# A change to a kernel

A Trainium2 kernel in raw Bass. Each change is traced through the code before it is run; then its result is given, and at the end why.

## The inputs

From the reference program:

~~~python
D_MODEL = 1024
BATCH = 1
SEQ = 128
DEPTH = 2
DEC_BATCH = 1
DEC_SEQ = 512
PAST_LEN = 128
GRID_W = 64
HEAD_DIM = 64
MLA_HEADS = 6
MLA_Q_LORA = 256
MLA_KV_LORA = 128
MLA_NOPE = 64
MLA_ROPE = 32
MLA_V = 64
NA_HEADS = 4
NA_WIN_ROWS = 8
NA_WIN_COLS = 16
GQA_HEADS = 6
GQA_KV_HEADS = 2
MIX_W = MLA_HEADS * MLA_V + NA_HEADS * HEAD_DIM + GQA_HEADS * HEAD_DIM
D_FF = -(-8 * D_MODEL // (3 * 256)) * 256
ROPE_THETA = 10000.0
Q_BLOCK = 128
EPS = 1e-6
NEG_INF = -1e30
OFF_CKV = MLA_Q_LORA
OFF_KROPE = OFF_CKV + MLA_KV_LORA
OFF_NA = OFF_KROPE + MLA_ROPE
OFF_GQA = OFF_NA + 3 * NA_HEADS * HEAD_DIM
OFF_GK = OFF_GQA + GQA_HEADS * HEAD_DIM
OFF_GV = OFF_GK + GQA_KV_HEADS * HEAD_DIM
IN_COLS = OFF_GV + GQA_KV_HEADS * HEAD_DIM
kernel_name = 'hybrid_mla_natten_gqa_diffusion_step'
~~~

The reference program's inputs, by name, type and shape:

~~~text
x_prompt: float32 [1, 128, 1024]
x_sample: float32 [1, 512, 1024]
cache_mla_ckv: float32 [1, 2, 128, 128]
cache_mla_krope: float32 [1, 2, 128, 32]
cache_na_k: float32 [1, 2, 128, 4, 64]
cache_na_v: float32 [1, 2, 128, 4, 64]
cache_gqa_k: float32 [1, 2, 128, 2, 64]
cache_gqa_v: float32 [1, 2, 128, 2, 64]
c: float32 [1, 1024]
c_ctx: float32 [1024]
w_ada: float32 [2, 1024, 6144]
b_ada: float32 [2, 6144]
norm_mix_g: float32 [2, 1024]
norm_ffn_g: float32 [2, 1024]
w_in: float32 [2, 1024, 1824]
mla_q_norm_g: float32 [2, 256]
mla_kv_norm_g: float32 [2, 128]
w_q_up: float32 [2, 256, 576]
w_kv_up: float32 [2, 128, 768]
na_rpb: float32 [2, 4, 15, 31]
gqa_q_norm_g: float32 [2, 64]
gqa_k_norm_g: float32 [2, 64]
w_out: float32 [2, 1024, 1024]
w_gate: float32 [2, 1024, 2816]
w_up: float32 [2, 1024, 2816]
w_down: float32 [2, 2816, 1024]
final_norm_g: float32 [1024]
~~~

## The kernel

This version passes the check below. Parts that the changes do not touch are left out, as marked.

~~~python
from contextlib import ExitStack
import concourse.bass as bass
from concourse import mybir
F32 = mybir.dt.float32
F32R = mybir.dt.float32r
ALU = mybir.AluOpType
ACT = mybir.ActivationFunctionType
AX = mybir.AxisListType
P = 128
DM = 1024
KD = DM // P
LAT, CTX, T = 512, 128, 640
HALF = T // 2
NT = T // P
# ... lines 15 to 17 left out
OFF_CKV, OFF_KR, OFF_G = 256, 384, 416
G_K = OFF_G + 384
G_V = OFF_G + 512
# ... lines 21 to 23 left out
G_CHUNKS = 4
IC = 6
ICW = IN_COLS // IC
QW = 576
# ... lines 28 to 40 left out
KEYS = 768
# ... lines 42 to 44 left out
HEADS = [("na", h) for h in range(4)] + [("mla", h) for h in range(6)] + [("gqa", h) for h in range(6)]
# ... lines 46 to 58 left out
def key_slot(g):
    kind, h = HEADS[g]
    return (h // 3, h % 3 == 0) if kind == "gqa" else (g % 2, True)
def prep_steps(g):
    kind, h = HEADS[g]
    if kind == "mla":
        s = [("Qa", g), ("Ka", g), ("QKb", g)]
        if h < 2:
            s.append(("Kpe", g))
        return s
    return [("Ka", g), ("Qa", g), ("Qb", g)] if key_slot(g)[1] else [("Qa", g), ("Qb", g)]
def schedule():
    def before_bank7(g):
        steps = [("BM", g)] if HEADS[g][0] == "na" else []
        return steps + [("C", g)]
    slots = 5 * NH + 7
    extra = [[] for _ in range(2 * slots)]
    def spread(steps, first, count):
        for n, st in enumerate(steps):
            extra[2 * first + n * 2 * count // len(steps)].append(st)
    for g in range(NH):
        at = [0, 5, 7, 8] if g % 2 else [0, 2, 4, 6, 8, 9]
        turns = []
        if g + 1 < NH:
            extra[10 * g] += before_bank7(g + 1)
            turns += [("M",) + s for s in prep_steps(g + 1)]
        if g % 2 == 0:
            if HEADS[g][0] == "mla":
                turns += [("M", "Va", g), ("M", "Vb", g)]
            else:
# ... lines 89 to 103 stand in the diff
    trans = []
    for g in range(NH):
        trans += [("T", g, m) for m in range(5)]
    for n in range(slots):
        if n < 5 * NH:
            order.append(("S", n // 5, n % 5))
# ... lines 110 to 113 left out
        if prompt:
            order.append(("TP", k // 10 - 1))
        order += extra[2 * n]
        if 0 <= k < len(trans):
            order.append(trans[k])
        if prompt:
            order.append(("OF", k // 10 - 1))
        order += extra[2 * n + 1]
# ... lines 122 to 131 left out
LATE_G = 3
# ... lines 133 to 144 left out
def build(nc, a, out):
    ctx = ExitStack()
    with ctx:
        def sem(name):
            return ctx.enter_context(nc.semaphore(name))
        def sb(name, shape, dt=F32, scope=ctx):
            return scope.enter_context(nc.sbuf_tensor(name, shape, dt))
# ... lines 152 to 154 left out
        still = sb("still", [P, 512], F32R, s0)
        s0.close()
        ada_w = sb("ada_w", [P, 2, DM])
        mod = sb("mod", [P, DEPTH, NADA, 2])
        coef = sb("coef", [P, 2, KD, 2])
        rstd = sb("rstd", [P, T])
# ... lines 161 to 167 stand in the diff
        qn_g = sb("qn_g", [P, DEPTH, 2])
        kv_g = sb("kv_g", [P, P])
        g8 = sb("g8", [P, 512])
        rope = sb("rope", [P, 4, 2, 96])
        mask = sb("mask", [P, NA_COLS // ROWS])
# ... lines 173 to 219 left out
        qm = sb("qm", [P, NT, QW])
# ... lines 221 to 234 left out
        K = sb("K", [P, 2, 2, KEYS], F32R)
# ... lines 236 to 240 left out
        ztmp = sb("ztmp", [P, 512])
# ... lines 242 to 271 left out
        wi_ready = sem("wi_ready")
        z_ps = sem("z_ps")
        z_done = sem("z_done")
# ... lines 275 to 285 left out
        cT_ready = sem("cT_ready")
# ... lines 287 to 289 left out
        qm_done = sem("qm_done")
        q_roped = sem("q_roped")
        g_norm = sem("g_norm")
        g_roped = sem("g_roped")
        kv_out = sem("kv_out")
# ... lines 295 to 300 stand in the diff
        misc_ps = sem("misc_ps")
        misc_hi = sem("misc_hi")
        misc_done = sem("misc_done")
        kc_hi = sem("kc_hi")
        v_hi = sem("v_hi")
# ... lines 306 to 337 left out
        pool_own = sem("pool_own")
# ... lines 339 to 342 left out
        passed_po = sem("passed_po")
        y_out = sem("y_out")
        XD = KD + FB * KD
        def settled(eng, passed):
            eng.sem_inc(passed, 1)
# ... lines 348 to 351 left out
        def v_sources(g, q):
# ... lines 353 to 355 left out
            for slot in range(2):
                c0 = NA_V + 64 * (h + slot) if kind == "na" else G_V + 64 * ((h + slot) // 3)
                cc = 64 * (h + slot) if kind == "na" else 64 * ((h + slot) // 3)
                cache = vc_na if kind == "na" else vc_g
                d0 = 128 * slot
                res.append((V[:, pair % 2, q, 0:NT, d0:d0 + 64], z[:, 0:NT, c0:c0 + 64], V[:, pair % 2, 0, 0:NT, d0:d0 + 64]))
                res.append((V[:, pair % 2, q, 5, d0:d0 + 64], cache[:, cc:cc + 64], V[:, pair % 2, 0, 5, d0:d0 + 64]))
# ... lines 363 to 399 left out
        def norm_unit(po, l, u):
# ... lines 401 to 404 left out
            elif kind == "na":
# ... lines 406 to 408 left out
            po.wait_ge(rinv_ready, l * UNITS + u + 1)
            po.tensor_scalar(t, t, rinv[:, u:u + 1], 1.0, ALU.mult, ALU.mult).then_inc(p_ready, 1)
        @block.sync
        def _(sp):
# ... lines 413 to 419 left out
            def wi_load(l, c):
                if c >= 2:
                    sp.wait_ge(wi_ready, l * IC + c - 1)
                sp.dma_start(wi_raw[:, c % 2], a["w_in"][l, :, c * ICW:(c + 1) * ICW]
                             .rearrange("(k p) n -> p k n", p=P)).then_inc(wi_in[c % 2], 16)
            for l in range(DEPTH):
                if l == 0:
                    sp.dma_start(silu_c[:], a["cond"].unsqueeze(0).broadcast_to([P, 2, DM])).then_inc(cond_in, 16)
# ... lines 428 to 451 left out
                for c in range(1, IC):
                    if c + 1 < IC:
# ... lines 454 to 462 left out
                sp.wait_ge(z_done, l * IC * NT + IC * NT)
                window(sp, l, 0)
                for name, c0, w in (("o_kr", OFF_KR, 32), ("o_nak", NA_K, 256), ("o_nav", NA_V, 256), ("o_gv", G_V, P)):
                    sp.dma_start(out[name][l], z[:, tile, c0:c0 + w]).then_inc(kv_out, 16)
                sp.wait_ge(c_norm, l * NT + NT)
                sp.dma_start(out["o_ckv"][l], z[:, tile, OFF_CKV:OFF_KR]).then_inc(norm_out, 16)
# ... lines 469 to 476 left out
                for o in range(KD):
# ... lines 478 to 481 left out
                    if o == 1:
# ... lines 483 to 486 left out
                        if l + 1 < DEPTH:
                            sp.dma_start(silu_f[:], a["cond"].unsqueeze(0).broadcast_to([P, 2, DM])).then_inc(cond_in, 16)
# ... lines 489 to 514 left out
        def _(pe):
# ... lines 516 to 531 left out
            def end_norm(n):
                pe.wait_ge(acc_pool, n // 2 * (KD - 3))
                pe.wait_ge(x_done, n // 2 * XD)
                token_sums(n, rstd, True, False)
# ... lines 536 to 547 left out
            def misc_step(l, what, g):
# ... lines 549 to 552 left out
                settled(pe, passed_pe)
                if what in ("Qa", "Qb"):
                    if kind == "mla" and g == 4:
                        pe.wait_ge(q_roped, 8 * l + 8)
                    if kind == "gqa" and what == "Qa" and h == 0:
                        pe.wait_ge(g_roped, l * 4 + 4)
                        settled(pe, passed_pe)
                if what == "Qa" or (what == "Ka" and kind != "mla") or what in ("Qb", "QKb"):
                    ts_ = range(4) if what in ("Qa", "Ka") else [4]
                    for t in ts_:
                        o0 = (t % 4) * P
                        if kind == "mla":
                            m = pe.transpose(ps[0:96, 7, o0:o0 + P], qm[:, t, h * 96:(h + 1) * 96], ident[:])
                            if what == "QKb" and h < 2:
                                m = pe.transpose(ps[0:96, 7, P:2 * P], z[:, t, OFF_KR - 64:OFF_G], ident[:])
                        else:
                            qc = (NA_Q if kind == "na" else OFF_G) + 64 * h
                            kc = NA_K + 64 * h if kind == "na" else G_K + 64 * (h // 3)
                            c0 = kc if what == "Ka" else qc
                            if kind == "gqa" and what == "Ka" and h == 0 and t == 0:
                                pe.wait_ge(g_roped, l * 4 + 4)
                                pe.wait_ge(g_norm, l * NT + NT)
                                settled(pe, passed_pe)
# ... lines 576 to 578 left out
                    if what == "QKb":
                        m = split_mm(ps[0:64, 7, 256:512], wkv[:, 0, h * P:h * P + 64], wkv[:, 1, h * P:h * P + 64],
                                     ckvT[:, 0, LAT:KEYS], ckvT[:, 1, LAT:KEYS], True, True)
                elif what == "Ka":
                    if g == 4:
                        pe.wait_ge(wkv_ready, l + 1)
                    m = split_mm(ps[0:64, 7, :], wkv[:, 0, h * P:h * P + 64], wkv[:, 1, h * P:h * P + 64],
                                 ckvT[:, 0, 0:LAT], ckvT[:, 1, 0:LAT], True, True)
                elif what == "Kpe":
                    for t in range(4):
                        m = pe.transpose(ps[0:96, 7, t * P:(t + 1) * P], z[:, t, OFF_KR - 64:OFF_G], ident[:])
                else:
                    tiles = [0, 1, 2, 3] if what == "Va" else [4, 5]
                    for n, t in enumerate(tiles):
                        k0 = {4: 640, 5: LAT}.get(t, t * P)
# ... lines 594 to 599 left out
            def latents(l, e):
                if e < 3:
                    for t in range(4):
                        m = pe.transpose(ps[:, latent_bank(e), t * P:(t + 1) * P], z[:, t, e * P:(e + 1) * P], ident[:])
                else:
                    pe.wait_ge(qm_done, l * 2 * NT + 7)
                    for n in range(3):
                        m = pe.transpose(ps[:, latent_bank(e), n * P:(n + 1) * P], z[:, 4, n * P:(n + 1) * P], ident[:])
# ... lines 608 to 614 stand in the diff
                    pe.wait_ge(qm_done, l * 2 * NT + n - 1)
                for e in range(2):
                    m = split_mm(ps[:, query_bank(n), 0:288], cqT[:, e, 0, t * P:(t + 1) * P], cqT[:, e, 1, t * P:(t + 1) * P],
                                 wq[:, e, 0, j * 288:(j + 1) * 288], wq[:, e, 1, j * 288:(j + 1) * 288], e == 0, e == 1)
                m.then_inc(qm_ps, 1)
            def ada_natural(pair):
# ... lines 621 to 627 left out
            for l in range(DEPTH):
# ... lines 629 to 643 left out
                for c in range(IC):
                    pe.wait_ge(wi_ready, l * IC + c + 1)
# ... lines 646 to 654 left out
                    for t in range(NT):
                        n = c * NT + t
                        if n >= 6:
                            pe.wait_ge(z_done, l * IC * NT + n - 5)
# ... lines 659 to 662 left out
                pe.wait_ge(z_done, l * IC * NT + IC * NT)
# ... lines 664 to 676 left out
                for s in SCHED:
                    if s[0] == "S":
# ... lines 679 to 689 left out
                        elif kind == "na":
                            m0, m1 = NA_M[i]
                            w = (m1 - m0 + 1) * P
                            parts = [(bk, 0, w, m0 * P), (bk, w, P, LAT)]
                        else:
                            parts = [(bk, 0, HALF, 0), (bk + 1, 0, HALF, HALF)]
                        for n, (bank, c0, w, k0) in enumerate(parts):
                            dst = ps[:, bank, c0:c0 + w]
                            first = c0 == 0
                            if kind == "mla":
                                m = split_mm(dst, Q[0:96, gb, 0, qs], Q[0:96, gb, 1, qs], K[0:96, kb, 0, k0:k0 + w],
                                             K[0:96, kb, 1, k0:k0 + w], first, True)
                            else:
                                pe.matmul(dst, Q[:, gb, 0, qs], K[:, kb, 0, k0:k0 + w], start=first, stop=False,
                                          skip_group_check=True)
# ... lines 705 to 715 stand in the diff
                        kind = HEADS[g][0]
                        n = T_AT[s]
                        if mt == 0:
                            pe.wait_ge(p_ready, l * UNITS + 5 * g + 4)
                        if n >= 2:
                            pe.wait_ge(pT_ready, l * TS + n - 1)
                        a0, a1 = na_range(mt) if kind == "na" else (0, 3)
                        for i in range(a0, a1 + 1):
                            if kind == "na":
# ... lines 725 to 731 left out
                        def pv(g=g, mt=mt, n=n, a0=a0, a1=a1):
                            pair, slot = g // 2, g % 2
                            if slot == 0 and mt == 0:
                                if kind_of_pair(pair) == "mla":
                                    pe.wait_ge(misc_done, l * NM + MISC_AT[("Vb", 2 * pair)] + 1)
                                else:
# ... lines 738 to 743 stand in the diff
                            lh, ll = (V[:, pair % 2, q, vt, 64 * slot:64 * slot + P] for q in range(2))
                            m = split_mm(ps[:, 6, c0:c1], lh, ll, pT_at(n, 0, c0, c1), pT_at(n, 1, c0, c1),
                                         slot == 0 and mt == 0, False)
                            m.then_inc(pv_done, 1)
                        pending.append(pv)
                    elif s[0] == "TP":
# ... lines 750 to 767 left out
                        pending.append(pvp)
                    elif s[0] == "CT":
                        latents(l, s[1])
                    elif s[0] == "QU":
# ... lines 772 to 789 left out
                token_sums(n, rstd, True, False)
# ... lines 791 to 856 left out
        def _(sc):
# ... lines 858 to 865 left out
            def rms(n):
                sc.wait_ge(ss_done, n + 1)
                sums = ps[:, NORM_BANK[n], 0:2 * NT].rearrange("p (t a) -> p t a", a=2)[:, :, 0]
                sc.activation(rms5[:], sums, ACT.Sqrt, scale=1.0 / DM, bias=eps[:]).then_inc(rms_ready, 1)
            def modulated(l, nrm):
# ... lines 871 to 873 left out
                for k in range(KD):
# ... lines 875 to 878 left out
                    for q, (c0, c1) in enumerate(((0, LAT), (LAT, T))):
# ... lines 880 to 888 left out
            def cached_keys(l, g):
# ... lines 890 to 893 left out
                if kind == "na":
                    sc.activation(K[:, kb, 0, LAT:640], kc_na[:, h, :], ACT.Copy).then_inc(kc_hi, 1)
                elif kind == "gqa" and new_keys:
                    sc.activation(K[:, kb, 0, LAT:640], kc_g[:, h // 3, :], ACT.Copy).then_inc(kc_hi, 1)
                elif kind == "mla" and h < 2:
                    sc.activation(K[64:96, kb, 0, LAT:640], kc_pe[64:96, :], ACT.Copy).then_inc(kc_hi, 1)
            def misc_hi_part(l, what, g):
# ... lines 901 to 906 left out
                if what == "Qa":
                    i = sc.activation(Q[0:hi, gb, 0, 0:LAT], ps[0:hi, bank, :], ACT.Copy, scale=scale)
                elif what in ("Qb", "QKb"):
                    i = sc.activation(Q[0:hi, gb, 0, LAT:T], ps[0:hi, bank, 0:P], ACT.Copy, scale=scale)
                    if kind == "mla":
                        if h < 2:
                            sc.activation(K[64:96, kb, 0, 640:KEYS], ps[64:96, 7, P:2 * P], ACT.Copy)
                        i = sc.activation(K[0:64, kb, 0, LAT:KEYS], ps[0:64, 7, 256:512], ACT.Copy)
                    if kind != "mla" and new_keys:
                        for r0 in (0, 64):
                            i = sc.activation(K[r0:r0 + 64, kb, 0, 640:KEYS], ps[0:64, bank, P:2 * P], ACT.Copy)
                elif what == "Ka":
                    for r0 in (0,) if kind == "mla" else (0, 64):
                        i = sc.activation(K[r0:r0 + 64, kb, 0, 0:LAT], ps[0:64, 7, :], ACT.Copy)
                elif what == "Kpe":
                    i = sc.activation(K[64:96, kb, 0, 0:LAT], ps[64:96, 7, :], ACT.Copy)
# ... lines 923 to 930 left out
            def latents_hi(l, e):
                bank = latent_bank(e)
                sc.wait_ge(cT_ps, l * 4 + e + 1)
                settled(sc, passed_sc)
                if e < 2:
                    i = sc.activation(cqT[:, e, 0, 0:LAT], ps[:, bank, :], ACT.Copy, scale=qn_g[:, l, e:e + 1])
                elif e == 2:
                    i = sc.activation(ckvT[:, 0, 0:LAT], ps[:, bank, :], ACT.Copy)
                else:
                    for q in range(2):
                        sc.activation(cqT[:, q, 0, LAT:T], ps[:, bank, q * P:(q + 1) * P], ACT.Copy, scale=qn_g[:, l, q:q + 1])
                    i = sc.activation(ckvT[:, 0, 640:KEYS], ps[:, bank, 2 * P:3 * P], ACT.Copy)
                i.then_inc(cT_hi, 1)
            def queries_out(l, n):
                t, j = n // 2, n % 2
                sc.wait_ge(qm_ps, l * 2 * NT + n + 1)
                sc.activation(qm[:, t, j * 288:(j + 1) * 288], ps[:, query_bank(n), 0:288], ACT.Copy).then_inc(qm_done, 1)
            def exponentials(l, u):
# ... lines 949 to 958 left out
                elif kind == "na":
# ... lines 960 to 964 left out
                sc.activation(dst, src, ACT.Exp, bias=negmax[:, u:u + 1], accum_out=rsum[:, u:u + 1]).then_inc(exp_done, 1)
            for k in range(KD):
                sc.dma_start(x[:, k, :], a["x"][k * P:(k + 1) * P, :]).then_inc(x_in, 16)
            for l in range(DEPTH):
                if l == 0:
                    sc.wait_ge(cond_in, 16)
                    sc.activation(silu_c[:], silu_c[:], ACT.Silu).then_inc(silu_done, 1)
                    sc.wait_ge(cond_k_in, 16)
                    sc.activation(silu_k[:], silu_k[:], ACT.Silu).then_inc(silu_k_done, 1)
                    for dst, src in ((b_ada, a["b_ada"]), (norm_g, a["norm_g"]), (ident, a["ident"]), (fin_g, a["fin_g"]),
                                     (qn_g, a["qn_g"]), (rope, a["rope"]), (mask, a["mask"])):
# ... lines 976 to 984 left out
                def g_square(t, squares):
                    if t:
                        sc.wait_ge(gstat, l * NT + t)
                    sc.activation(squares, z[:, t, OFF_G:G_V], ACT.Square).then_inc(gsq, 1)
                def g_rms():
                    sc.wait_ge(cstat_ms, 2 * l + 2)
                    sc.activation(stat[:, :, 2:10], stat[:, :, 2:10], ACT.Sqrt).then_inc(cstat_rms, 1)
                def wi_split(c):
                    sc.wait_ge(wi_in[c % 2], 16 * (l * (IC // 2) + c // 2 + 1))
                    if c >= 2:
                        sc.wait_ge(z_ps, l * IC * NT + (c - 1) * NT)
                    sc.activation(wi[:, c % 2, 0], wi_raw[:, c % 2], ACT.Copy).then_inc(wi_hi, 1)
                wi_split(0)
                modulated(l, 0)
                wi_split(1)
                for c in range(IC):
                    for t in range(NT):
# ... lines 1002 to 1012 stand in the diff
                        sc.wait_ge(wq_in, 16 * l + 16)
                        sc.activation(wq[:, :, 0, :], wq_raw[:], ACT.Copy).then_inc(wqk_hi, 1)
                    if c == 3:
                        sc.wait_ge(z_done, l * IC * NT + 2 * NT)
                        for t in range(NT):
                            sc.activation(rstd[:, 0:256], z[:, t, 0:256], ACT.Square, accum_out=stat[:, t, 0:1]).then_inc(act_own, 1)
                            sc.wait_ge(act_own, l * 2 * NT + 2 * t + 1)
# ... lines 1020 to 1029 stand in the diff
                for what, g in MISC[:3]:
                    misc_hi_part(l, what, g)
                for e in range(3):
                    latents_hi(l, e)
                for s in SCHED:
                    if s[0] == "S":
                        for u in in_flight(S_AT[s], 1):
                            exponentials(l, u)
                    elif s[0] in ("T", "TP"):
# ... lines 1039 to 1041 left out
                        else:
                            a0, a1 = na_range(s[2]) if HEADS[s[1]][0] == "na" else (0, 3)
# ... lines 1044 to 1047 left out
                        sc.activation(pT_at(n, 0, c0, c1), ps[:, 4 + n % 2, c0:c1], ACT.Copy).then_inc(pT_hi, 1)
                    elif s[0] == "OL":
                        sc.wait_ge(pv_done, l * TS + T_AT[("TP", s[1])])
                        sc.activation(hT[:, PAIR_TILE[s[1]], 0, 0:LAT], ps[:, 6, :], ACT.Copy).then_inc(o_hi, 1)
                    elif s[0] == "OP":
                        sc.wait_ge(pv_done, l * TS + T_AT[("TP", s[1])] + 1)
# ... lines 1054 to 1060 stand in the diff
                    elif s[0] == "M":
                        misc_hi_part(l, *s[1:])
                    elif s[0] == "WK":
                        sc.wait_ge(wkv_in, 16 * l + 16)
# ... lines 1065 to 1074 stand in the diff
                        if pair >= 2:
                            sc.wait_ge(pv_done, l * TS + T_AT[("TP", pair - 2)] + 1)
                        else:
                            sc.wait_ge(vz_done, 2 * l + pair + 1)
# ... lines 1079 to 1085 stand in the diff
                        sc.wait_ge(y_ps, l * XD + o - 1)
                    sc.activation(wo[:, o % 2, 0], wo_raw[:, o % 2], ACT.Copy).then_inc(wo_hi, 1)
                    if o >= 3:
                        square(2 * l + 1, l * XD + 2, o - 3)
# ... lines 1090 to 1096 stand in the diff
                        sc.activation(gw[:, w, 0, :, cols], gw_raw[:, w, :, cols], ACT.Copy).then_inc(gw_hi, 1)
                sc.wait_ge(gw_in, 32 * l * FB + 32)
                gw_split(0, 0)
                gw_split(0, 1)
                for k in range(5, KD):
# ... lines 1102 to 1108 stand in the diff
                        for hf_ in range(2):
                            sc.wait_ge(gu_ps, base * 2 + 4 * j + hf_ + 1)
                            sc.activation(sl[:, hf_], ps[:, 4 * j + hf_, 0:HALF], ACT.Silu).then_inc(sl_ready, 1)
                        if j == 0:
                            sc.wait_ge(dw_in, 16 * (l * FB + b) + 16)
                            sc.wait_ge(y_ps, l * XD + KD + b * KD)
# ... lines 1115 to 1117 left out
                            sc.activation(act[:, j, 0, hf_ * HALF:(hf_ + 1) * HALF], mm[:, hf_], ACT.Copy).then_inc(act_hi, 1)
                        if not last:
                            if j == 0:
                                sc.wait_ge(gw_in, 32 * (l * FB + b) + 64)
                            sc.wait_ge(gu_ps, base * 2 + 4 * j + 4)
                            gw_split(b + 1, j)
# ... lines 1124 to 1130 stand in the diff
                rms(2 * l + 2)
        @block.vector
        def _(ve):
            def f(t):
                return t.bitcast(F32)
            def lo(dst, src, hi):
# ... lines 1137 to 1152 left out
            def ada_bias(l, t0, t1):
                ve.wait_ge(dots, 2 * dot_at(l, t1))
                ve.tensor_tensor(mod[:, l, t0:t1, :], mod[:, l, t0:t1, :],
                                 b_ada[:, l, t0:t1].unsqueeze(2).broadcast_to([P, t1 - t0, 2]), ALU.add).then_inc(ada_done, 1)
            def coefs(l, nrm):
                t0 = 24 * nrm + 8
                ve.wait_ge(ada_done, 2 * l + nrm + 1)
                ve.scalar_tensor_tensor(out=coef[:, nrm], in0=mod[:, l, t0:t0 + KD, :], scalar=1.0,
                                        in1=norm_g[:, l, nrm, :].unsqueeze(2).broadcast_to([P, KD, 2]),
                                        op0=ALU.add, op1=ALU.mult).then_inc(coef_done, 1)
            def add_square(l, k):
                ve.wait_ge(sq_ready, (2 * l + 1) * KD + k + 1)
                if k == 1:
                    ve.tensor_tensor(rstd[:], sq[:, 0], sq[:, 1], ALU.add).then_inc(acc_dve, 1)
                elif k >= 2:
                    ve.wait_ge(acc_dve, l * (KD - 2) + k - 1)
                    ve.tensor_tensor(rstd[:], rstd[:], sq[:, k % 2], ALU.add).then_inc(acc_dve, 1)
# ... lines 1170 to 1172 left out
            def spread():
                return ps[:, 6:8, :].rearrange("p a b -> p (a b)")[:, 0:T]
            def modulated(l, nrm):
# ... lines 1176 to 1179 left out
                for k in range(KD + 1):
                    if k < KD:
                        if k >= 2:
                            ve.wait_ge(h_hi, base + k - 1)
                        ve.tensor_tensor(tn[:, k % 2], x[:, k], spread(), ALU.mult).then_inc(tn_ready, 1)
                        if k in HF_DVE:
# ... lines 1186 to 1189 left out
                            for q, (c0, c1) in enumerate(((0, LAT), (LAT, T))):
# ... lines 1191 to 1198 left out
            def residual(l, y, o, banks, part):
                ve.wait_ge(y_ps, y)
                for hf_, c0, c1, q in ((0, 0, HALF, 0), (1, HALF, LAT, 0), (1, LAT, T, 1)):
# ... lines 1202 to 1206 left out
            def cached_keys(l, g):
                kind, h = HEADS[g]
                gb, (kb, new_keys) = g % 2, key_slot(g)
                if kind == "na":
                    n, src, r = g, kc_na[0:64, h, :], slice(0, 64)
                elif kind == "gqa" and new_keys:
                    n, src, r = 6 + kb, kc_g[0:64, h // 3, :], slice(0, 64)
                elif kind == "mla" and h < 2:
                    n, src, r = g, kc_pe[64:96, :], slice(64, 96)
# ... lines 1216 to 1222 stand in the diff
                kind, h = HEADS[g]
                gb, (kb, new_keys) = g % 2, key_slot(g)
                bank = misc_bank(what, g)
                ve.wait_ge(misc_hi, l * NM + MISC_AT[(what, g)] + 1)
                if what in ("Qa", "Qb", "QKb"):
                    c0, c1 = (0, LAT) if what == "Qa" else (LAT, T)
# ... lines 1229 to 1234 left out
                    if what == "QKb":
                        if h < 2:
                            lo(K[64:96, kb, 1, 640:KEYS], ps[64:96, 7, P:2 * P], K[64:96, kb, 0, 640:KEYS])
                        i = lo(K[0:64, kb, 1, LAT:KEYS], ps[0:64, 7, 256:512], K[0:64, kb, 0, LAT:KEYS])
                    if what == "Qb" and kind != "mla" and new_keys:
                        i = lo(K[0:64, kb, 1, 640:KEYS], ps[0:64, bank, P:2 * P], K[0:64, kb, 0, 640:KEYS])
                elif what == "Ka":
                    r = slice(0, 64)
                    i = lo(K[r, kb, 1, 0:LAT], ps[r, 7, :], K[r, kb, 0, 0:LAT])
                elif what == "Kpe":
                    i = lo(K[64:96, kb, 1, 0:LAT], ps[64:96, 7, :], K[64:96, kb, 0, 0:LAT])
# ... lines 1246 to 1251 left out
            def latents_lo(l, e):
                bank = latent_bank(e)
                ve.wait_ge(cT_hi, l * 4 + e + 1)
                if e < 2:
                    i = ve.scalar_tensor_tensor(out=cqT[:, e, 1, 0:LAT], in0=ps[:, bank, :], scalar=qn_g[:, l, e:e + 1],
                                                in1=f(cqT[:, e, 0, 0:LAT]), op0=ALU.mult, op1=ALU.subtract)
                elif e == 2:
                    i = lo(ckvT[:, 1, 0:LAT], ps[:, bank, :], ckvT[:, 0, 0:LAT])
                else:
                    for q in range(2):
                        ve.scalar_tensor_tensor(out=cqT[:, q, 1, LAT:T], in0=ps[:, bank, q * P:(q + 1) * P],
                                                scalar=qn_g[:, l, q:q + 1], in1=f(cqT[:, q, 0, LAT:T]),
                                                op0=ALU.mult, op1=ALU.subtract)
                    i = lo(ckvT[:, 1, 640:KEYS], ps[:, bank, 2 * P:3 * P], ckvT[:, 0, 640:KEYS])
                i.then_inc(cT_ready, 1)
            ve.sem_inc(x_done, 1)
            ve.sem_inc(act_ready, 1)
            for l in range(DEPTH):
# ... lines 1270 to 1277 left out
                def g_sum(t, squares):
                    ve.wait_ge(gsq, l * NT + t + 1)
                    ve.tensor_reduce(stat[:, t, 2:10], squares.rearrange("p (h d) -> p h d", h=8), AX.X, ALU.add).then_inc(gstat, 1)
                def g_mean():
                    ve.wait_ge(gstat, l * NT + NT)
                    ve.tensor_scalar(stat[:, :, 2:10], stat[:, :, 2:10], 1.0 / 64, EPS, ALU.mult, ALU.add).then_inc(cstat_ms, 1)
                def g_scale(t):
                    zg = z[:, t, OFF_G:G_V].rearrange("p (h d) -> p h d", h=8)
# ... lines 1286 to 1289 left out
                    ve.tensor_tensor(zg, zg, stat[:, t, 2:10].unsqueeze(2).broadcast_to([P, 8, 64]), ALU.mult).then_inc(dve_own, 1)
                    ve.wait_ge(dve_own, l * NT + t + 1)
                    ve.tensor_tensor(z[:, t, OFF_G:G_V], z[:, t, OFF_G:G_V], g8[:], ALU.mult).then_inc(g_norm, 1)
                def wi_split(c):
                    ve.wait_ge(wi_hi, l * IC + c + 1)
                    lo(wi[:, c % 2, 1], wi_raw[:, c % 2], wi[:, c % 2, 0]).then_inc(wi_ready, 1)
                wi_split(0)
                if l == 0:
                    ve.wait_ge(const_in, 16 * 7)
                    ve.wait_ge(ada_n_ps, BY_PE // 2)
                    ve.tensor_tensor(mod[:, 0, 0:BY_PE, :], ps[:, 3, 0:2 * BY_PE].rearrange("p (t q) -> p t q", q=2),
                                     b_ada[:, 0, 0:BY_PE].unsqueeze(2).broadcast_to([P, BY_PE, 2]), ALU.add)
                    ada_bias(l, BY_PE, ADA1)
                    coefs(l, 0)
                modulated(l, 0)
                for c in range(1, IC):
                    wi_split(c)
                    if c == IC - 1:
# ... lines 1308 to 1317 stand in the diff
                    if c == 4:
                        ve.wait_ge(wqk_hi, 3 * l + 1)
                        lo(wq[:, :, 1, :], wq_raw[:], wq[:, :, 0, :]).then_inc(wq_ready, 1)
                ve.wait_ge(cstat_rms, 2 * l + 1)
                ve.reciprocal(stat[:, :, 0:2], stat[:, :, 0:2]).then_inc(cstat, 1)
                ve.wait_ge(cstat, 2 * l + 1)
                ve.wait_ge(small_in, (l + 1) * 160)
                for t in range(NT):
                    ve.tensor_scalar(z[:, t, 0:256], z[:, t, 0:256], stat[:, t, 0:1], None, ALU.mult)
                    ve.scalar_tensor_tensor(out=z[:, t, OFF_CKV:OFF_KR], in0=z[:, t, OFF_CKV:OFF_KR],
# ... lines 1328 to 1337 left out
                for s in SCHED:
                    if s[0] == "S":
# ... lines 1340 to 1346 left out
                        elif kind == "na":
# ... lines 1348 to 1358 left out
                    elif s[0] in ("T", "TP"):
# ... lines 1360 to 1362 left out
                        else:
                            a0, a1 = na_range(s[2]) if HEADS[s[1]][0] == "na" else (0, 3)
# ... lines 1365 to 1367 left out
                    elif s[0] in ("OL", "OP"):
                        o = PAIR_TILE[s[1]]
                        part, bank, c0, c1 = (0, 6, 0, LAT) if s[0] == "OL" else (1, 7, LAT, T)
                        ve.wait_ge(o_hi, l * 2 * NP + 2 * s[1] + part + 1)
                        lo(hT[:, o, 1, c0:c1], ps[:, bank, 0:c1 - c0], hT[:, o, 0, c0:c1]).then_inc(o_ready, 1)
                    elif s[0] == "CL" or s[0] == "CT":
                        latents_lo(l, s[1])
                    elif s[0] == "C":
                        cached_keys(l, s[1])
                    elif s[0] == "M":
                        misc_lo_part(l, *s[1:])
                    elif s[0] == "WK":
# ... lines 1380 to 1389 stand in the diff
                        for dst, src, hi in v_sources(g, 1):
                            i = lo(dst, src, hi)
                        i.then_inc(v_ready, 1)
                    elif s[0] == "GZ" and l == 0:
                        g_scale(s[1])
# ... lines 1395 to 1419 left out
                if l == 0:
                    ve.wait_ge(dots, 2 * dot_at(0, NADA - 1) + 2)
                    ve.tensor_tensor(mod[:, 0, GATE[0]:NADA, :], mod[:, 0, GATE[0]:NADA, :],
                                     b_ada[:, 0, GATE[0]:NADA].unsqueeze(2).broadcast_to([P, KD, 2]), ALU.add)
# ... lines 1424 to 1467 left out
            for k in range(KD):
                ve.scalar_tensor_tensor(out=x[:, k], in0=x[:, k], scalar=fin_g[:, k:k + 1], in1=spread(),
                                        op0=ALU.mult, op1=ALU.mult).then_inc(y_ready, 1)
        @block.gpsimd
        def _(po):
            def rotate(own, n, d, view, cos, sin, tmp):
                w = d // 4
                halves = view.rearrange("p h (a b w) -> p h a b w", a=2, b=2)
                s4 = sin.rearrange("p (a b w) -> p a b w", a=2, b=2)
                t4 = tmp.rearrange("p h (a b w) -> p h a b w", a=2, b=2)
                for b in range(2):
                    po.tensor_tensor(t4[:, :, :, b, :], halves[:, :, :, 1 - b, :],
                                     s4[:, :, b, :].unsqueeze(1).broadcast_to([P, n, 2, w]), ALU.mult).then_inc(pool_own, 1)
                po.wait_ge(pool_own, own + 2)
                po.tensor_tensor(view, view, cos.unsqueeze(1).broadcast_to([P, n, d]), ALU.mult).then_inc(pool_own, 1)
                po.wait_ge(pool_own, own + 3)
                return po.tensor_tensor(view, view, tmp, ALU.add)
            OWN = 3 * 12
            po.memset(ones[:], 1.0).then_inc(ones_set, 1)
            po.memset(eps[:], EPS).then_inc(ones_set, 1)
            def add_squares(l):
                for k in range(1, KD - 2):
                    po.wait_ge(sq_ready, (2 * l + 2) * KD + k + 1)
                    if k == 1:
                        po.tensor_tensor(rstd[:], sq[:, 0], sq[:, 1], ALU.add).then_inc(acc_pool, 1)
                    else:
                        po.wait_ge(acc_pool, l * (KD - 3) + k - 1)
                        po.tensor_tensor(rstd[:], rstd[:], sq[:, k % 2], ALU.add).then_inc(acc_pool, 1)
            for l in range(DEPTH):
                def g_rotate(t, turn):
                    po.wait_ge(g_norm, l * NT + t + 1)
                    view = z[:, t, OFF_G:G_V].rearrange("p (h d) -> p h d", h=8)
# ... lines 1500 to 1511 stand in the diff
                    for t in range(LATE_G):
                        g_rotate(t, rstd[:, 0:512])
# ... lines 1514 to 1520 stand in the diff
                        if h:
                            po.wait_ge(win_in, 16 * (3 * l + h))
                        else:
                            po.wait_ge(win_first, 16 * l + 16)
                        if h >= 2:
                            po.wait_ge(max_ready, l * UNITS + 5 * (h - 1))
                        for n in range(4):
# ... lines 1528 to 1531 left out
                            src = bass.AP(tensor=w.tensor, offset=w.offset + WIN - 1 - 15 * kc0,
                                          ap=[list(w.ap[0]), [-15, cols], [-1, ROWS]])
                            c0 = NA_OFF[n]
                            po.tensor_tensor(bias_h[:, h % 2, c0:c0 + cols * ROWS].rearrange("p (c r) -> p c r", r=ROWS), src,
                                             mask[:, c0 // ROWS:c0 // ROWS + cols].unsqueeze(2).broadcast_to([P, cols, ROWS]),
                                             ALU.add).then_inc(bias_ready, 1)
# ... lines 1538 to 1557 stand in the diff
                    elif s[0] == "QU" and s[1] == 9:
                        po.wait_ge(qm_ps, l * 2 * NT + 2 * NT)
                        value_zeros(1)
                    elif s[0] == "GZ" and (0 if l == 0 else LATE_G) <= s[1] < 4:
                        g_rotate(s[1], ztmp[:])
                add_squares(l)
def constants():
    import numpy as np
    t = np.arange(LAT)
# ... lines 1567 to 1575 left out
    rope = np.stack([np.concatenate([cg, cm], 1), np.concatenate([sg, sm], 1)], 1).reshape(4, P, 2, 96)
    rope = np.ascontiguousarray(rope.transpose(1, 0, 2, 3)).astype(np.float32)
    parts = []
    for n in range(4):
# ... lines 1580 to 1583 left out
        parts.append(np.where((k >= start) & (k < start + 16), 0.0, -1e30))
    mask = np.concatenate(parts, 1).astype(np.float32)
    return rope, mask, np.eye(P, dtype=np.float32)
def kernel(**inputs):
# ... lines 1588 to 1591 left out
    rope, mask, ident = constants()
    xs = g["x_sample"][0].reshape(ROWS, GRID_W, DM).transpose(1, 0, 2).reshape(LAT, DM)
# ... lines 1594 to 1597 left out
    arrays = {
# ... lines 1599 to 1608 left out
        "rope": rope, "mask": mask, "ident": ident,
# ... lines 1610 to 1628 left out
    ys = y[:LAT].reshape(GRID_W, ROWS, DM).transpose(1, 0, 2).reshape(1, LAT, DM)
    return (np.ascontiguousarray(y[LAT:])[None], np.ascontiguousarray(ys),
# ... lines 1631 to 1633 left out
~~~

## The check

Each version is built for the chip and then run in the instruction-level simulator with its race detector on. The run must end, and the outputs must be finite and agree with the reference within bounds. A version can fail by a data race, a semaphore race, a deadlock, NaN or inf, wrong values, a read of memory that it has not written, or a refusal by the build. The simulator fills memory that was never written with NaN and refuses most reads of bytes that still belong to an earlier tile.

## Change 1, to the kernel above

~~~diff
--- before.py
+++ after.py
@@ -89,15 +89,16 @@
                 extra[10 * g + 7].append(("V", g))
         for n, st in enumerate(turns):
             extra[10 * g + at[n]].append(st)
-    spread([("CL", 0), ("CL", 1), ("CL", 2)], 0, 2)
-    for n in range(8):
-        extra[2 * (2 + n // 2) + 1].append(("QU", n))
-    extra[13].append(("CT", 3))
-    extra[15].append(("QU", 8))
-    extra[17].append(("QU", 9))
-    spread([("KR", t) for t in range(4)], 1, 4)
+    extra[3] += [("CL", 0), ("CL", 1)]
+    extra[5] += [("CL", 2)]
+    for n in range(0, 8, 2):
+        extra[6 + n] = [("QU", n), ("QU", n + 1)] + extra[6 + n]
+        extra[7 + n] += [("QE", n), ("QE", n + 1)]
+    extra[14] = [("CT", 3)] + extra[14]
+    for n in range(8, 10):
+        extra[2 * n] = [("QU", n)] + extra[2 * n]
+        extra[2 * n + 1].append(("QE", n))
     spread([("QR", t) for t in range(4)], 5, 8)
-    spread([("GS", t) for t in range(NT)] + [("GR",)], 8, 16)
     spread([("WK",)], 6, 1)
     spread([("GZ", t) for t in range(NT)], 25, 18)
     order = [("BM", 0)]
@@ -161,7 +162,7 @@
         rms5 = sb("rms5", [P, NT])
         rstd5 = sb("rstd5", [P, NT])
         eps = sb("eps", [P, 1])
-        warm = sb("warm", [P, 1])
+        warm = sb("warm", [P, 4])
         b_ada = sb("b_ada", [P, DEPTH, NADA])
         norm_g = sb("norm_g", [P, DEPTH, 2, KD])
         fin_g = sb("fin_g", [P, KD])
@@ -295,6 +296,7 @@
         norm_out = sem("norm_out")
         vz_done = sem("vz_done")
         still_set = sem("still_set")
+        key_zeros = sem("key_zeros")
         win_first = sem("win_first")
         win_in = sem("win_in")
         bias_ready = sem("bias_ready")
@@ -608,7 +610,7 @@
                 m.then_inc(cT_ps, 1)
             def queries(l, n):
                 t, j = n // 2, n % 2
-                pe.wait_ge(cT_ready, l * 4 + (3 if t < 4 else 4))
+                pe.wait_ge(cT_ready, l * 4 + (2 if t < 4 else 4))
                 if n == 0:
                     pe.wait_ge(wq_ready, l + 1)
                 if n >= 2:
@@ -705,11 +707,11 @@
                                 m = pe.matmul(dst, Q[:, gb, 0, qs], K[:, kb, 1, k0:k0 + w], start=False, stop=True,
                                               skip_group_check=True)
                         m.then_inc(s_ready, 1)
-                        if u < 2:
+                        if u < 3:
                             keep_busy(4, 3)
-                        if u == 9:
+                        if u == 10:
                             pe.wait_ge(qm_done, l * 2 * NT + 2 * NT)
-                        if kind == "na" and u >= 9:
+                        if kind == "na" and u >= 10:
                             keep_busy(1, 2)
                     elif s[0] == "T":
                         _, g, mt = s
@@ -738,6 +740,8 @@
                                     pe.wait_ge(v_ready, l * NV + v_at(pair) + 1)
                                 if pair > 0:
                                     pe.wait_ge(o_ready, l * 2 * NP + 2 * pair - 1)
+                            if n == 0:
+                                pe.wait_ge(cT_ready, l * 4 + 3)
                             pe.wait_ge(pT_ready, l * TS + n + 1)
                             vt = 5 if mt == 4 else mt
                             c0, c1 = a0 * P, (a1 + 1) * P
@@ -1002,11 +1006,11 @@
                         n = c * NT + t
                         sc.wait_ge(z_ps, l * IC * NT + n + 1)
                         sc.activation(z[:, t, c * ICW:(c + 1) * ICW], ps[:, n % 6, 0:ICW], ACT.Copy).then_inc(z_done, 1)
-                        if c == 4 and t == (NT - 1 if (l == 0) else 1):
+                        if c == 4 and t == (NT - 1 if l == 0 else 1):
                             sc.wait_ge(cstat_ms, 2 * l + 1)
                             sc.activation(stat[:, :, 0:2], stat[:, :, 0:2], ACT.Sqrt).then_inc(cstat_rms, 1)
-                            if not (l == 0):
-                                g_rms()
+                            g_rms()
+                            sc.activation(warm[:, 3:4], eps[:], ACT.Exp)
                     if c + 2 < IC:
                         wi_split(c + 2)
                     if c == 2:
@@ -1020,10 +1024,9 @@
                             i = sc.activation(rstd[:, 0:P], z[:, t, OFF_CKV:OFF_KR], ACT.Square, accum_out=stat[:, t, 1:2])
                             i.then_inc(act_own, 1)
                             sc.wait_ge(act_own, l * 2 * NT + 2 * t + 2)
-                        if l:
-                            sc.wait_ge(z_done, l * IC * NT + G_CHUNKS * NT)
-                            for t in range(NT):
-                                g_square(t, rstd[:, 0:512])
+                        sc.wait_ge(z_done, l * IC * NT + G_CHUNKS * NT)
+                        for t in range(NT):
+                            g_square(t, rstd[:, 0:512])
                 sc.wait_ge(z_done, l * IC * NT + IC * NT)
                 sc.wait_ge(small_in, (l + 1) * 160)
                 cached_keys(l, 0)
@@ -1054,7 +1057,7 @@
                         sc.activation(hT[:, PAIR_TILE[s[1]], 0, LAT:T], ps[:, 7, 0:P], ACT.Copy).then_inc(o_hi, 1)
                     elif s[0] == "CT":
                         latents_hi(l, s[1])
-                    elif s[0] == "QU":
+                    elif s[0] == "QE":
                         queries_out(l, s[1])
                     elif s[0] == "C":
                         cached_keys(l, s[1])
@@ -1065,10 +1068,6 @@
                         settled(sc, passed_sc)
                         sc.activation(wkv[:, 0], wkv_raw[:], ACT.Copy).then_inc(wqk_hi, 1)
                         sc.activation(ckvT[:, 0, LAT:640], kc_mla[:], ACT.Copy).then_inc(wqk_hi, 1)
-                    elif s[0] == "GS" and l == 0:
-                        g_square(s[1], ztmp[:])
-                    elif s[0] == "GR" and l == 0:
-                        g_rms()
                     elif s[0] == "V":
                         g = s[1]
                         pair = g // 2
@@ -1079,7 +1078,7 @@
                         for dst, src, _ in v_sources(g, 0):
                             i = sc.activation(dst, src, ACT.Copy)
                         i.then_inc(v_hi, 1)
-                sc.activation(warm[:], eps[:], ACT.Sqrt)
+                sc.activation(warm[:, 0:1], eps[:], ACT.Sqrt)
                 for o in range(KD):
                     sc.wait_ge(wo_in[o % 2], 16 * (l * (KD // 2) + o // 2 + 1))
                     if o >= 2:
@@ -1090,7 +1089,7 @@
                     if o == 2 and l + 1 < DEPTH:
                         sc.wait_ge(cond_in, 32)
                         sc.activation(silu_f[:], silu_f[:], ACT.Silu).then_inc(silu_done, 1)
-                        sc.activation(warm[:], eps[:], ACT.Sqrt)
+                        sc.activation(warm[:, 0:1], eps[:], ACT.Sqrt)
                 def gw_split(b, j):
                     cols = slice(j * P, (j + 1) * P)
                     for w in range(2):
@@ -1102,7 +1101,7 @@
                     square(2 * l + 1, l * XD + 2, k)
                 rms(2 * l + 1)
                 modulated(l, 1)
-                sc.activation(warm[:], eps[:], ACT.Silu)
+                sc.activation(warm[:, 0:1], eps[:], ACT.Silu)
                 def ffn_block(b, last):
                     base = (l * FB + b) * 4
                     for j in range(2):
@@ -1124,7 +1123,7 @@
                 with sc.Fori(0, FB - 1) as b:
                     ffn_block(b, False)
                 ffn_block(FB - 1, True)
-                sc.activation(warm[:], eps[:], ACT.Sqrt)
+                sc.activation(warm[:, 0:1], eps[:], ACT.Sqrt)
                 sc.wait_ge(act_ready, (l + 1) * FB * 4 + 1)
                 for k in range(KD):
                     square(2 * l + 2, (l + 1) * XD + 1 - KD + 1, k)
@@ -1216,7 +1215,9 @@
                 else:
                     return
                 ve.wait_ge(kc_hi, l * 8 + n + 1)
-                if kind == "gqa" or kind == "na" and h < 2:
+                if kind == "na" and h == 0:
+                    ve.wait_ge(key_zeros, l + 1)
+                if kind == "gqa":
                     ve.memset(K[64:P, kb, 1, :].bitcast(F32), 0.0)
                 lo(K[r, kb, 1, LAT:640], src, K[r, kb, 0, LAT:640])
             def misc_lo_part(l, what, g):
@@ -1308,10 +1309,9 @@
                         ve.wait_ge(act_own, (l + 1) * 2 * NT)
                         ve.tensor_scalar(stat[:, :, 0:1], stat[:, :, 0:1], 1.0 / 256, EPS, ALU.mult, ALU.add)
                         ve.tensor_scalar(stat[:, :, 1:2], stat[:, :, 1:2], 1.0 / P, EPS, ALU.mult, ALU.add).then_inc(cstat_ms, 1)
-                        if l:
-                            for t in range(NT):
-                                g_sum(t, rstd[:, 0:512])
-                            g_mean()
+                        for t in range(NT):
+                            g_sum(t, rstd[:, 0:512])
+                        g_mean()
                     if l == 0:
                         for t in REST[REST_AT[c]:REST_AT[c + 1]]:
                             ada(l, t)
@@ -1380,10 +1380,6 @@
                         ve.wait_ge(wqk_hi, 3 * l + 3)
                         lo(wkv[:, 1], wkv_raw[:], wkv[:, 0])
                         lo(ckvT[:, 1, LAT:640], kc_mla[:], ckvT[:, 0, LAT:640]).then_inc(wkv_ready, 1)
-                    elif s[0] == "GS" and l == 0:
-                        g_sum(s[1], ztmp[:])
-                    elif s[0] == "GR" and l == 0:
-                        g_mean()
                     elif s[0] == "V":
                         g = s[1]
                         ve.wait_ge(v_hi, l * NV + v_at(g // 2) + 1)
@@ -1500,12 +1496,21 @@
                     tmp = turn.rearrange("p (h d) -> p h d", h=8)
                     if t:
                         po.wait_ge(g_roped, l * 4 + t)
-                    rotate(l * OWN + (24 if l == 0 or t >= LATE_G else 0) + 3 * t, 8, 64, view, rope[:, t, 0, 0:64], rope[:, t, 1, 0:64], tmp).then_inc(g_roped, 1)
+                    rotate(l * OWN + (24 if l == 0 or t >= LATE_G else 12) + 3 * t, 8, 64, view, rope[:, t, 0, 0:64], rope[:, t, 1, 0:64], tmp).then_inc(g_roped, 1)
                     po.wait_ge(g_roped, l * 4 + t + 1)
                 def value_zeros(half):
                     zeros = V[:, half, 0, 0, 64:P].bitcast(F32)
                     po.memset(bass.AP(tensor=zeros.tensor, offset=zeros.offset, ap=[list(zeros.ap[0]), [192, 12], [1, 64]]),
                               0.0).then_inc(vz_done, 1)
+                po.wait_ge(z_done, l * IC * NT + 2 * NT)
+                for t in range(4):
+                    if t:
+                        po.wait_ge(q_roped, l * 8 + t)
+                    rotate(l * OWN + 3 * t, 1, 32, z[:, t, OFF_KR:OFF_G].unsqueeze(1), rope[:, t, 0, 64:96], rope[:, t, 1, 64:96],
+                           rstd[:, LAT:LAT + 32].unsqueeze(1)).then_inc(q_roped, 1)
+                po.wait_ge(wi_ready, l * IC + IC)
+                settled(po, passed_po)
+                po.memset(K[:, :, 1, :].bitcast(F32), 0.0).then_inc(key_zeros, 1)
                 po.wait_ge(dots, 2 * dot_at(l, NADA - 1 if l else REST[-1]) + 2)
                 po.memset(still[:].bitcast(F32), 0.0).then_inc(still_set, 1)
                 if l:
@@ -1514,7 +1519,6 @@
                 po.wait_ge(z_done, l * IC * NT + IC * NT)
                 settled(po, passed_po)
                 value_zeros(0)
-                turned = 0
                 for s in SCHED:
                     if s[0] == "BM":
                         h = s[1]
@@ -1538,20 +1542,14 @@
                         if h + 1 < 4:
                             po.wait_ge(bias_ready, l * 16 + 4 * h + 4)
                             window(po, l, h + 1)
-                    elif s[0] in ("KR", "QR"):
+                    elif s[0] == "QR":
                         t = s[1]
-                        if s[0] == "QR":
-                            po.wait_ge(qm_done, l * 2 * NT + 2 * t + 2)
-                        if turned:
-                            po.wait_ge(q_roped, l * 8 + turned)
-                        if s[0] == "KR":
-                            n, view = 1, z[:, t, OFF_KR:OFF_G].unsqueeze(1)
-                        else:
-                            n, view = 6, qm[:, t, :].rearrange("p (h d) -> p h d", h=6)[:, :, 64:96]
-                        tmp = rstd[:, 0:32 * n].rearrange("p (h d) -> p h d", h=n)
-                        rotate(l * OWN + (3 * LATE_G if l else 0) + 3 * turned, n, 32, view, rope[:, t, 0, 64:96], rope[:, t, 1, 64:96],
+                        po.wait_ge(qm_done, l * 2 * NT + 2 * t + 2)
+                        po.wait_ge(q_roped, l * 8 + 4 + t)
+                        view = qm[:, t, :].rearrange("p (h d) -> p h d", h=6)[:, :, 64:96]
+                        tmp = rstd[:, 0:192].rearrange("p (h d) -> p h d", h=6)
+                        rotate(l * OWN + 12 + (3 * LATE_G if l else 0) + 3 * t, 6, 32, view, rope[:, t, 0, 64:96], rope[:, t, 1, 64:96],
                                tmp).then_inc(q_roped, 1)
-                        turned += 1
                     elif s[0] == "S":
                         for u in in_flight(S_AT[s], 2):
                             norm_unit(po, l, u)
~~~

### Trace

Step 1. Hunks in order.
- Schedule: CL0 and CL1 move to extra[3], CL2 to extra[5]. QU pairs go to extra[6,8,10,12], and a new step QE goes to extra[7,9,11,13]. CT3 goes to extra[14], QU8/QU9 to extra[16]/[18], QE8/QE9 to extra[17]/[19]. KR, GS and GR vanish.
- `warm` becomes [P, 4]; a new semaphore `key_zeros` appears.
- PE: `queries` waits cT_ready +2 instead of +3. keep_busy limits become u<3 and u>=10. The first pv waits cT_ready +3.
- ACT: g_square and g_rms of layer 0 move into the projection loop, on rstd. There is an Exp into warm[:, 3:4], QE drives `queries_out`, and the other warm writes narrow to column 0.
- DVE: key_zeros wait instead of a memset for the na heads; g_sum/g_mean run early in both layers.
- Pool: key rotations run early with rstd[:, 512:544], K low halves are memset, and the own offsets change.

Step 2. Pool counter. `rotate` makes three pool_own increments and waits own+2 and own+3. Layer 0: keys 0,3,6,9; QR at 12+0+3t = 12..21; g_rotate at 24+3t = 24..33, total 36 = OWN. QR sits at extra[10,14,18,22] and GZ begins at extra[50], so execution follows that order. Layer 1: keys 36..45, g_rotate t<3 at 48,51,54, QR at 36+12+9 = 57,60,63,66, and g_rotate 3 at 36+24+9 = 69. The numbers are contiguous, ending at 72.

Step 3. q_roped. Keys wait 8l+t for t=1..3 and give four increments. QR waits 8l+4+t: for t=0 it is 4, already produced; for t=3 it is 7, produced by QR2. Eight per layer still meets PE's `q_roped, 8 * l + 8` before head 4's Qa, which precedes Kpe's read of z. The early key rotation therefore reaches its reader by a wait.

Step 4. Are z columns 384:416 written when Pool starts? ICW = 1824/6 = 304, so chunk 1 covers 304..607 and z_done 10 covers chunks 0 and 1 for all five tiles. Concurrent ACT writes are at columns 608 and up. ACT squares read 0:256, 256:384 and 416:928, disjoint from 384:416. `o_kr` reads `tile`, whose definition is left out; the rotation covers tiles 0..3, as before. The rope table is behind DVE's const_in wait, which feeds coefs, modulated input, matmul and then z_done.

Step 5. rstd. Pool scratch 512:544 is apart from ACT's 0:256, 0:128 and 0:512. The norm's PE reads of rstd precede the modulated input and hence z_done. QR's scratch rstd[:, 0:192] follows qm_done, which ACT issues after its g_rms wait on cstat_ms 2l+2; that comes from g_mean after gstat 5, so DVE has finished reading rstd.

Step 6. Could the early squares deadlock in layer 0? ACT after c=3 has z_done 20, which its wait needs, and has already issued wi_split(5). g_square(1) waits gstat 1. DVE reaches c=5 by wi_hi 6 (issued) and, at c=4, wqk_hi 1 (issued at ACT c=2). act_own 10 has been produced by the squares. DVE then runs g_sum 0..4 alternately with ACT. ACT at c=4, t=4 waits cstat_ms 1, then 2 in g_rms; both are issued before DVE waits cstat_rms. g_sum precedes the c=5 share of REST, so no cycle forms here. Chunks 0..3 end at 1216, beyond G_V=928.

Step 7. The K memset. Pool waits wi_ready 6(l+1), from DVE's last split, runs `settled`, and zeros K[:, both, 1, :]. GpSimd may write SBUF, so it is legal. ACT's cached keys write only half 0. DVE's first low-half write waits `key_zeros, l + 1`; the later kb=1 writes are behind it on DVE, and PE's score reads come after DVE's misc_done. Na heads write rows 0:64 of the low half, so rows 64:128 stay zero through heads 0..3; gqa keeps its own memset. Is K laid over bytes still in use then? The allocation scopes are left out. The wait matches an overlay on wi_raw, whose last reader is that split, but an overlay on wi would still be read by PE. This cannot be closed from printed lines.

Step 8. Does the delayed `still_set` stall anyone? Pool now waits for wi_ready 6 first. In layer 0 the dots of REST[-1] come from the same DVE loop. In layer 1 it is a new delay; PE's wait on still_set is left out. wi_ready 6 needs ACT's split 5, which needs PE's z_ps of chunk 3, so only a PE wait before that chunk would close a cycle. Nothing printed shows one.

Step 9. Queries. QU0 at extra[6] waits cT_ready 2, and CL0, CL1 are at extra[3]. They read cqT e=0,1 only, exactly those two. ckvT of e=2 is first read at head 4, behind wkv_ready, which DVE issues at extra[12] after CL2. QU2 waits qm_done 1 from QE0 at extra[7]. QU6/QU7 wait 5 and 6 from extra[11]. CT3 at extra[14] waits 7, given by QE6 at extra[13]. QU8 waits cT_ready 4 and qm_done 7; QU9 waits 8, from QE7 at extra[13]. Every producer precedes its consumer in schedule order.

Step 10. PSUM banks. latent_bank and query_bank bodies are left out. Banks 4 and 5 take the T transposes and bank 6 takes pv. With cT_ready only 2 before the queries, a third latent in bank 6 needs protection, and `if n == 0: pe.wait_ge(cT_ready, l * 4 + 3)` stands before the first pv write. CT3's wait on qm_done 7 fits sharing the even query bank; QU8 then waits cT_ready 4. Whether an early query bank is the third latent's bank is not printed.

Step 11. keep_busy. It runs for u=0,1,2, and QU0 follows S3 on the same engine, so no query result lies there yet. Resumption moves to u=10, one slot after QU9 in slot 9, and waits qm_done 10. s_ready for u=10 is issued before that wait. ACT's QE9 in extra[19] needs only qm_ps 10, so it is released.

Step 12. QE on other engines: DVE and Pool have no printed branch for it, and PE's chain tests QU. Pool's `s[1] == 9` branch waits qm_ps 10, issued by PE in the same slot; PE's slot 6 needs p_ready 4, which earlier norm units have given. V at extra[7] on ACT needs vz_done 1, issued by Pool before its schedule. QR3 at extra[22] has qm_done 8 from extra[13].

Step 13. warm[:, 3:4] is within [P, 4] and nobody reads it. The Exp reads eps, set at the start. g_scale for layer 0 follows g_rms; ztmp is now used only by Pool's g_rotate, behind g_norm.

Step 14. No fault follows from the printed lines. The riskiest new access is Pool's memset of K while the projection still runs, guarded by `po.wait_ge(wi_ready, l * IC + IC)` with `settled`, and toward DVE by `ve.wait_ge(key_zeros, l + 1)`. What remains is the unseen layout of K and the third latent's bank; a data race would be the likeliest failure. The forecast is a pass.

Verdict before the run: it passes the check (chance of passing: 82 in 100).

### Result

The version passed the check. It also gave the right result on a Trainium2 chip.

## Why change 1 passed

A near version failed with a data race:

~~~text
RaceCondition: Serialization hazard (Pool instruction with Q7 core 4 writing SBUF partitions 64-79 then Pool instruction with Q7 core 0 writing SBUF partitions 64-79): the earlier instruction is Pool instruction #23 and engine Pool is only synchronized with Pool instructions through #22 when the current instruction issues; two Q7 cores both reading, or both writing, the same 16 SBUF partitions at the same time can corrupt data and hang the Pool engine (seen on trn2 hardware). Make the Pool engine wait for the earlier instruction's completion before it issues the current one.
Earlier instruction:
[cut]
~~~

From that version to this one:

~~~diff
--- before.py
+++ after.py
@@ -710,7 +710,7 @@
                         if u < 3:
                             keep_busy(4, 3)
-                        if u == 9:
+                        if u == 10:
                             pe.wait_ge(qm_done, l * 2 * NT + 2 * NT)
-                        if kind == "na" and u >= 9:
+                        if kind == "na" and u >= 10:
                             keep_busy(1, 2)
                     elif s[0] == "T":
@@ -1511,5 +1511,5 @@
                 po.wait_ge(wi_ready, l * IC + IC)
                 settled(po, passed_po)
-                po.memset(K[64:P, :, 1, :].bitcast(F32), 0.0).then_inc(key_zeros, 1)
+                po.memset(K[:, :, 1, :].bitcast(F32), 0.0).then_inc(key_zeros, 1)
                 po.wait_ge(dots, 2 * dot_at(l, NADA - 1 if l else REST[-1]) + 2)
                 po.memset(still[:].bitcast(F32), 0.0).then_inc(still_set, 1)
~~~

The easiest break is the added K memset on Pool. The last key rotation (t=3) ends in `po.tensor_tensor(view, view, tmp, ALU.add)`, which only raises q_roped. Between that add and the memset, Pool's only printed wait is on wi_ready; of `settled` only `eng.sem_inc(passed, 1)` is printed, and no printed wait covers that add.

In the near version the memset was `K[64:P, :, 1, :]`. Pool cores are counted from the operand's start partition, so core 0 wrote partitions 64-79. The add starts at partition 0, so its core 4 writes 64-79. The message names exactly this: core 4 in Pool instruction #23, then core 0, with Pool synchronized only through #22. That #23 is that last add is likely; the cut message does not name the line.

`po.memset(K[:, :, 1, :].bitcast(F32), 0.0)` starts at partition 0. Each core then writes the same 16 partitions as in the add and takes its shares in turn, so no second core meets it. The deciding rule, that two Q7 cores must not both write the same 16 partitions unordered, comes from the message. The Trainium skill (GPSIMD Engine Reference) adds that consecutive Pool instructions are no barrier between cores.

The other difference between the two versions moves PE's keep_busy limit and its qm_done wait from u = 9 to u = 10; it changes no Pool instruction and so does not bear on the message.

The wider memset also clears rows 0:64. DVE's low-half writes come later, behind `ve.wait_ge(key_zeros, l + 1)`.

The trace in hindsight. The pass was forecast, but the risk the near version exposes was not examined. Step 7 took the memset against ACT, DVE and PE and never asked which Q7 core serves which partitions, or whether the last rotation had finished. Step 14 named the right instruction as riskiest, though for overlays and DVE only.

The counters of steps 2 and 3, the qm_done and cT_ready values of step 9, and the columns of step 4 recount as given.

Steps 7, 8 and 10 left doubts on unprinted lines: K's overlay, PE's still_set wait and the third latent's bank. The pass settles that none of them fails the check. Step 12's slot for the first transpose also rested on left-out lines.

To carry over. When a change adds a Pool instruction on a partition slice that does not start at 0, compare its core map with that of each earlier Pool instruction not yet waited for on the same partitions. Different cores both reading, or both writing, the same 16 partitions need a completion wait, an explicit drain or the same start partition.
